# A change to a kernel

A Trainium2 kernel in raw Bass. Each change is traced through the code before it is run; then its result is given, and at the end why.

## The inputs

From the reference program:

~~~python
D_MODEL = 1024
BATCH = 1
SEQ = 1024
DEPTH = 1
CHUNK = 64
Q_BLOCK = 128
PLE_DIM = 256
D_FF = 4 * D_MODEL
EPS = 1e-6
GLA_HEADS = 4
GLA_DK = D_MODEL // 16
GLA_DV = D_MODEL // 8
GLA_GATE_RANK = 16
GLA_TAU = 16.0
GLA_WIDTH = GLA_HEADS * GLA_DV
MLA_HEADS = 8
MLA_NOPE = 64
MLA_ROPE = 32
MLA_V = 64
MLA_QK = MLA_NOPE + MLA_ROPE
MLA_Q_RANK = 256
MLA_KV_RANK = 128
MLA_WIDTH = MLA_HEADS * MLA_V
ROPE_THETA = 10000.0
D_MIX = GLA_WIDTH + MLA_WIDTH
IN_SPLITS = (GLA_HEADS * GLA_DK, GLA_HEADS * GLA_DK, GLA_WIDTH, GLA_GATE_RANK,
             GLA_WIDTH, MLA_Q_RANK, MLA_KV_RANK, MLA_ROPE)
D_IN = (GLA_HEADS * GLA_DK * 2 + GLA_WIDTH * 2 + GLA_GATE_RANK
        + MLA_Q_RANK + MLA_KV_RANK + MLA_ROPE)
POOL_WINDOWS = (2, 4, 8, 16)
N_POOL_GROUPS = len(POOL_WINDOWS)
POOL_WIDTH = D_MODEL // 2
POOL_GC = POOL_WIDTH // N_POOL_GROUPS
HEAD_DIM = 64
N_Q_HEADS = (D_MODEL // 2) // HEAD_DIM
N_KV_HEADS = 2
GROUP = N_Q_HEADS // N_KV_HEADS
WINDOW = 128
BLOCK = 128
def setup_inputs(seed=0):
    out = dict(first_inputs(seed))
    for name, value in second_inputs(seed + 1).items():
        if name != "x":
            out[name + "_2"] = value
    return out
def setup_inputs(seed=0):
    import zlib
    import numpy as np
    out = dict(_drawn_inputs(seed))
    spreads = {}
    factors = {'gla_gate_b': 2.89,
     'mla_q_norm': 6.879,
     'mla_kv_norm': 3.632,
     'qk_norm_q': 6.492,
     'qk_norm_k': 6.408,
     'ple_norm': 14.731,
     'b_ple_gate': 14.937,
     'b_in_2': 4.556,
     'attn_sinks_2': 8.0,
     'gla_gate_w2': 3.274,
     'gla_out_norm': 3.25}
    for name, (base, spread) in spreads.items():
        noise = np.random.default_rng([zlib.crc32(name.encode()), seed]).standard_normal(out[name].shape)
        drawn = base * np.exp(spread * noise) if base else spread * noise
        out[name] = __import__('jax').numpy.asarray(drawn.astype(out[name].dtype))
    for name, factor in factors.items():
        out[name] = (out[name] * factor).astype(out[name].dtype)
    return out
~~~

## The kernel

This version passes the check below. Parts that the changes do not touch are left out, as marked.

~~~python
import math
from contextlib import ExitStack
import concourse.bass as bass
import numpy as np
from concourse import mybir
F32 = mybir.dt.float32
F32R = mybir.dt.float32r
I32 = mybir.dt.int32
ACT = mybir.ActivationFunctionType
ALU = mybir.AluOpType
AX_X = mybir.AxisListType.X
P = 128
S = 1024
D = 1024
DT = D // P
HALF = 512
WIN = S // P
EPS = 1e-6
CHUNK = 64
GH, GDK, GDV, GRANK = 4, 64, 128, 16
NCH = S // CHUNK
MH, NOPE, ROPE, QKD = 8, 64, 32, 96
LEVELS = [32, 16, 8, 4, 2, 1]
PIECES = [(qt, c0, min((qt + 1) * P - c0, HALF)) for qt in range(WIN) for c0 in range(0, (qt + 1) * P, HALF)]
PIECES_T = [(half, kt, max(half * HALF, kt * P), (half + 1) * HALF - max(half * HALF, kt * P))
            for half in range(2) for kt in range(4 * half + 4)]
HD, NQ, NKV = 64, 8, 2
POOL_W = (2, 4, 8, 16)
NEG = -1e30
B_PP, B_WIN, B_WOUT, B_MLP1 = 0, 2, 18, 26
# ... lines 31 to 36 left out
def build(nc, t):
    ctx = ExitStack()
    with ctx:
        base = (nc.sbuf_base + 31) // 32 * 32
        nc.bump_sbuf(int(207.75 * 1024) + base - nc.sbuf_base)
        def at(name, shape, kb, dt=F32):
            return nc.alloc_sbuf_tensor_at(name, shape, dt, offset=base + int(kb * 1024))
        def sem(name):
            return ctx.enter_context(nc.semaphore(name))
        XB, PB, QB_, WB, TB, RB, CB = 0, 32, 96, 160, 184, 192, 204
        X = at("X", [P, DT, S], XB)
        opP_hi, opP_lo = at("opP_hi", [P, DT, S], PB, F32R), at("opP_lo", [P, DT, S], PB + 32, F32R)
        opQ_hi, opQ_lo = at("opQ_hi", [P, DT, S], QB_, F32R), at("opQ_lo", [P, DT, S], QB_ + 32, F32R)
        w_stage = at("w_stage", [P, 2, 1024], WB)
        w_hi, w_lo = at("w_hi", [P, 2, 1024], WB + 8, F32R), at("w_lo", [P, 2, 1024], WB + 16, F32R)
        T = at("T", [P, 2, S], TB)
# ... lines 53 to 56 left out
        ident = at("ident", [P, P], CB + 0.5)
        col = at("col", [P, NCOL], CB + 1)
        small = at("small", [P, 64], CB + 1.5)
        eps_c, one_c, halfpi_c = small[:, 0:1], small[:, 1:2], small[:, 2:3]
        p_hi, p_lo = at("p_hi", [P, 2, S], QB_, F32R), at("p_lo", [P, 2, S], QB_ + 8, F32R)
        p_f = at("p_f", [P, 2, S], QB_ + 16)
        ppout = at("ppout", [P, DT, S], QB_ + 32)
        Z = at("Z", [P, 16, S], QB_)
# ... lines 65 to 71 stand in the diff
        lmask = at("lmask", [P, len(LEVELS), CHUNK], RB + 9.5, I32)
        SC = at("SC", [P, 2, 2, WIN, P], PB)
        ST8 = at("ST8", [P, 2, NCH, P], PB + 16)
        KDT = at("KDT", [P, WIN, 256], PB + 32)
        QX = at("QX", [P, 2, S], PB + 40)
        SQG = at("SQG", [P, 2, S], PB + 48)
        decay = small[:, 8:40]
        head_root = [KE[h // 2][:, h % 2, :] for h in range(GH)]
        head_gate = [E[:, 0, :], E[:, 1, :], Bc[:, 0, :], Bc[:, 1, :]]
        LSQ = at("LSQ", [P, 3, S], XB)
        LRT = at("LRT", [P, 2, S], XB + 16)
        QK = at("QK", [P, 2, 2, S], XB)
        SQ = at("SQ", [P, 2, S], XB + 16)
        SW = at("SW", [P, 2, S], XB + 24)
        RR = at("RR", [P, 2, S], PB)
        CT, SN = at("CT", [P, S], PB + 8), at("SN", [P, S], PB + 12)
        PT = at("PT", [P, 4, HALF], PB + 32)
        VA = at("VA", [P, 2, WIN, P], PB + 40)
# ... lines 90 to 93 left out
        mrow = at("mrow", [P, P], QB_ + 20.5)
        pos_i = at("pos_i", [P, S], XB + 28, I32)
        ang, kf, ki = at("ang", [P, S], PB + 56), at("kf", [P, S], PB + 60), at("ki", [P, S], XB + 24, I32)
        mx8 = small[:, 40:48]
        mxb = small[:, 48:52]
        Z2 = at("Z2", [P, 10, S], QB_)
        tabC, tabS = at("tabC", [P, S], QB_ + 40), at("tabS", [P, S], QB_ + 44)
        swq = at("swq", [P, 4, S], XB + 16)
# ... lines 102 to 112 stand in the diff
        icnt = at("icnt", [P, 4, 16], CB + 1.75)
        m8, e8, d8, r8 = (small[:, 48 + 0:56], small[:, 56:64], small[:, 8:16], small[:, 16:24])
        nm8 = small[:, 24:32]
        Xre = at("Xre", [P, DT, S], PB + 32)
        ps = ctx.enter_context(nc.psum_tensor("ps", [P, 8, HALF], F32))
        def banks(a, n):
            return ps[:, a:a + n, :].rearrange("p a b -> p (a b)")
        w_landed = [sem("w_landed0"), sem("w_landed1")]
        w_hi_done, w_lo_done = sem("w_hi_done"), sem("w_lo_done")
        mm_done, evac_done = sem("mm_done"), sem("evac_done")
        operand_hi, operand_ready = sem("operand_hi"), sem("operand_ready")
        sq_done, ssq_done, stat_done, r_done = sem("sq_done"), sem("ssq_done"), sem("stat_done"), sem("r_done")
        x_landed = [sem(f"x_landed{k}") for k in range(DT)]
        x_back = [sem("x_back0"), sem("x_back1")]
        p_landed, cst_landed, ones_set = sem("p_landed"), sem("cst_landed"), sem("ones_set")
        pp_mm, pp_evac, pp_spilled = sem("pp_mm"), sem("pp_evac"), sem("pp_spilled")
        act_step, dve_step, pool_step = sem("act_step"), sem("dve_step"), sem("pool_step")
        relu_sq = sem("relu_sq")
# ... lines 131 to 143 stand in the diff
            return ap.to_broadcast(shape)
        class Link:
            def __init__(self, eng, steps):
                self.eng, self.steps, self.n = eng, steps, 0
            def __call__(self, ins):
                ins.then_inc(self.steps, 1)
                self.n += 1
                self.eng.wait_ge(self.steps, self.n)
        def tile(ap, n):
            return ap[:, n, :] if isinstance(n, int) else ap[:, bass.ds(n, 1), :].rearrange("p a b -> p (a b)")
# ... lines 154 to 168 left out
        def _(sp):
            def load(b, turn, n, slot):
                if not (isinstance(b, int) and b < 2):
                    sp.wait_ge(w_lo_done, b - 1)
                sp.dma_start(w_stage[:, slot, :], t["w_stream"][bass.ds(b * P, P), :]).then_inc(w_landed[slot], 16)
# ... lines 174 to 176 left out
            sp.wait_ge(evac_done, B_WOUT)
            def head_weights(h, slot):
                if not isinstance(h, int) or h >= 2:
                    sp.wait_ge(m["job"], h * 12 - 20)
                sp.dma_start(wq_h[:, slot, :], t["w_uq"][bass.ds(h * P, P), :]).then_inc(m[f"w{slot}"], 16)
                sp.dma_start(wk_h[:, slot, :], t["w_uk"][bass.ds(h * P, P), :]).then_inc(m[f"w{slot}"], 16)
            def swap(h, slot):
                sp.wait_ge(m["nrm"], h * 2 + 2)
                if not isinstance(h, int) or h >= 1:
                    sp.wait_ge(m["rope"], h)
                sp.dma_start(SW[64:80, :, :], QK[80:96, slot, :, :]).then_inc(m["swap"], 16)
                sp.dma_start(SW[80:96, :, :], QK[64:80, slot, :, :]).then_inc(m["swap"], 16)
# ... lines 189 to 198 left out
            def residual(k, turn, slot):
                if not isinstance(k, int):
                    sp.wait_ge(x_back[slot], turn * 16)
                sp.dma_start(tile(X, k), t["xT"][bass.ds(k * P, P), :]).then_inc(x_back[slot], 16)
# ... lines 203 to 210 left out
        def _(pool):
            link = Link(pool, pool_step)
            pool.dma_start(col[:, :], t["cols"]).then_inc(cst_landed, 16)
            pool.dma_start(ident[:, :], t["ident"]).then_inc(cst_landed, 16)
# ... lines 215 to 219 left out
            pool.memset(one_c, 1.0).then_inc(ones_set, 1)
            pool.memset(halfpi_c, math.pi / 2).then_inc(ones_set, 1)
            pool.wait_ge(pp_evac, 8)
            pool.dma_start(t["pp_spill"].rearrange("(k p) n -> p k n", p=P), ppout[:, :, :]).then_inc(pp_spilled, 16)
            pool.wait_ge(ssq_done, 9)
            pool.dma_start(gw2[0:GRANK, :], t["gw2"]).then_inc(g["w2"], 16)
            pool.dma_start(lmask[:, :, :], t["lmask"]).then_inc(g["consts"], 16)
            pool.dma_start(dmask[:, :], t["dmask"]).then_inc(g["consts"], 16)
# ... lines 228 to 233 stand in the diff
            pool.wait_ge(g["gated"], GH)
            pool.dma_start(pos_i[64:96, :], t["positions"].partition_broadcast(ROPE)).then_inc(m["misc"], 16)
            pool.wait_ge(g["fin"], GH)
            pool.memset(QK[96:97, :, 1, :], -1.0).then_inc(m["consts"], 1)
            pool.wait_ge(m["consts"], 1)
            pool.memset(VA[:, 0, :, 64:128], 1.0).then_inc(m["consts"], 1)
            pool.wait_ge(m["consts"], 2)
            pool.memset(VA[:, 1, :, 0:64], 1.0).then_inc(m["consts"], 1)
            pool.wait_ge(m["consts"], 3)
            pool.memset(mrow[0:1, 0:64], 0.0).then_inc(m["consts"], 1)
            pool.wait_ge(m["consts"], 4)
            pool.memset(mrow[0:1, 64:128], NEG).then_inc(m["consts"], 1)
            pool.wait_ge(m["sin"], 2)
            with pool.Fori(0, MH) as h:
                pool.wait_ge(m["swap"], h * 32 + 32)
                pool.tensor_tensor(SW[64:96, :, :], SW[64:96, :, :], bc(SN[64:96, :].unsqueeze(1), [ROPE, 2, S]), ALU.mult)\
                    .then_inc(m["swn"], 1)
# ... lines 251 to 253 left out
            with pool.Fori(1, DT) as i:
                pool.wait_ge(pp_used, i)
                pool.wait_ge(pp_spilled, 16)
                pool.dma_start(T[:, 1, :], t["pp_spill"][bass.ds(i * P, P), :]).then_inc(pp_back, 16)
            pool.wait_ge(x_upd, DT)
            pool.dma_start(t["x_spill"].rearrange("(k p) n -> p k n", p=P), X[:, :, :]).then_inc(s["spill"], 16)
            pool.wait_ge(mm_done, B_WIN2)
            pool.dma_start(tabC[:, :], t["tabC"]).then_inc(s["consts"], 16)
            pool.dma_start(tabS[:, :], t["tabS"]).then_inc(s["consts"], 16)
            pool.dma_start(icnt[:, :, :], t["icnt"]).then_inc(s["consts"], 16)
            pool.wait_ge(r_done, 4)
            pool.dma_start(wpool[:, :, :], t["w_pool"]).then_inc(s["consts"], 16)
            pool.wait_ge(s["spill"], 16)
            pool.memset(kpad[:, 0:P], 0.0).then_inc(s["zero"], 1)
            pool.memset(vpad[:, 0, :], 0.0).then_inc(s["zero"], 1)
            pool.memset(swk[:, :], 0.0).then_inc(s["zero"], 1)
            pool.memset(swq[:, :, :], 0.0).then_inc(s["zero"], 1)
            pool.wait_ge(s["zero"], 4)
            for z, sw, tiles in ((8, swq[:, :, :], slice(4, 8)), (9, swk[:, :].unsqueeze(1), slice(8, 9))):
                pool.wait_ge(s["z"], z)
                for a in (0, 64):
                    for u, v in ((a, a + 8), (a + 8, a)):
                        pool.dma_start(sw[u:u + 8], Z2[v:v + 8, tiles, :]).then_inc(s["swap"], 16)
            pool.wait_ge(s["swap"], 128)
            pool.wait_ge(s["consts"], 64)
            for sw, n in ((swq[:, :, :], 4), (swk[:, :].unsqueeze(1), 1)):
                pool.tensor_tensor(sw, sw, bc(tabS[:, :].unsqueeze(1), [P, n, S]), ALU.mult).then_inc(s["swn"], 1)
            pool.wait_ge(s["pool"], 4)
            pool.dma_start(mask2[:, :, :], t["mask2"]).then_inc(s["consts"], 16)
            pool.wait_ge(mm_done, B_WO2)
# ... lines 284 to 293 left out
            pool.wait_ge(mm_done, B_MLP2 + 56)
# ... lines 295 to 301 left out
        def _(act):
# ... lines 303 to 308 left out
            def settle(done=ones_set, value=4):
                act.wait_ge(done, value)
# ... lines 311 to 440 left out
            act.sem_inc(m["exp"], 2)
# ... lines 442 to 469 left out
            def mlp(b0, hi, count0, last_group_steps):
                def up(gi):
                    def body(b, turn, n, slot, split_next=True):
# ... lines 473 to 476 left out
                        act.activation(tile(hi, n), T[:, slot, :], ACT.Copy).then_inc(operand_hi, 1)
# ... lines 478 to 523 left out
            for gi in range(4):
                act.wait_ge(s["pmm"], gi + 1)
                act.activation(X[:, gi, :], banks(2 * (gi % 2), 2), ACT.Copy,
                               scale=col[:, C_POOLS + gi:C_POOLS + gi + 1]).then_inc(s["y"], 1)
            for w in range(2):
                act.wait_ge(s["vtr"], w + 1)
                act.activation(vpad[:, 1 + 4 * w:5 + 4 * w, :].rearrange("p a b -> p (a b)"), ps[:, 4 + w, :], ACT.Copy)\
                   .then_inc(s["vtc"], 1)
            act.wait_ge(s["rope"], 2)
            act.wait_ge(r_done, 4)
            def blocks_in(n, slot):
                if not isinstance(n, int) or n >= 2:
                    act.wait_ge(s["qk"], n - 1)
                cols = bass.ds(n * P, P)
# ... lines 538 to 543 stand in the diff
                    act.wait_ge(s["tra"], n * 4)
                    act.wait_ge(s["den"], n)
                for h in range(NQ):
                    act.activation(P2[:, h, :], S2[:, h, :], ACT.Exp, bias=nm8[:, h:h + 1], accum_out=d8[:, h:h + 1])\
                       .then_inc(s["exp"], 1)
                act.activation(e8, m8, ACT.Exp).then_inc(s["exp"], 1)
            def attend(n, slot, more, blocks):
                for q in range(4):
                    act.wait_ge(s["tra"], n * 4 + (q + 1))
                    if q == 0:
                        act.wait_ge(s["pv"], n + 1)
                    act.activation(PT2[:, 2 * q:2 * q + 2, :, :].rearrange("p a b c -> p (a b c)"), ps[:, 4 + q % 2, :],
                                   ACT.Copy).then_inc(s["tca"], 1)
                if more:
# ... lines 558 to 570 stand in the diff
                attend(i * 2 + 1, 1, True, True)
            attend(6, 0, True, False)
            attend(7, 1, False, False)
            def split_y(k):
                if k == 0:
                    act.wait_ge(s["y"], 4)
                if k == 4:
                    act.wait_ge(s["otc"], 9)
                act.activation(opQ_hi[:, k, :], X[:, k, :], ACT.Copy).then_inc(operand_hi, 1)
            def merged(i, first):
                for j in range(2):
                    for q in range(3):
                        o = 3 * j + q
                        next_high(i * 6 + (B_MRG + o), i * 3 + (B_MRG + o) // 2, o % 2)
                        if first and o < 2:
# ... lines 586 to 595 left out
            for k in range(DT):
                act.wait_ge(s["mrg"], k + 2)
                if k == 0:
                    act.wait_ge(mm_done, B_WO2)
                act.activation(opQ_hi[:, k, :], X[:, k, :], ACT.Copy).then_inc(operand_hi, 1)
# ... lines 601 to 628 left out
        def _(v):
# ... lines 630 to 638 left out
            def low(hi, lo, src, count, n, cbase=None):
                v.wait_ge(operand_hi, n + (count + 1))
                h = tile(hi, n).bitcast(F32)
                if cbase is None:
                    ins = v.tensor_tensor(tile(lo, n), src, h, ALU.subtract)
                else:
                    ins = v.scalar_tensor_tensor(tile(lo, n), src, one(col, n + cbase), h, ALU.mult, ALU.subtract)
# ... lines 646 to 672 left out
            def win_step(b, turn, n, slot, split_next=True):
# ... lines 674 to 676 left out
                v.tensor_tensor(tile(Z, n), banks(2 * slot, 2), R[:, :], ALU.mult).then_inc(evac_done, 1)
# ... lines 678 to 683 left out
            for z in range(3):
                v.scalar_tensor_tensor(Z[:, z, :], Z[:, z, :], col[:, C_QN + z:C_QN + z + 1], LRT[:, z // 2, :],
                                       ALU.mult, ALU.mult).then_inc(m["lat"], 1)
            stream(v, B_WIN + 8, 4, win_step, 8)
            v.wait_ge(g["logit"], 2)
            for pr in range(2):
                v.tensor_scalar(KE[0][:, pr, :], banks(4 + 2 * pr, 2), col[:, C_GATEB + pr:C_GATEB + pr + 1], None,
                                ALU.add).then_inc(g["lin"], 1)
            stream(v, B_WIN + 12, 2, win_step, 12)
            v.wait_ge(g["soft"], 1)
            kef = KE[0][:, :, :].rearrange("p a b -> p (a b)")
            v.wait_ge(g["lin"], 2)
            link(v.scalar_tensor_tensor(kef, kef, 0.0, E[:, :, :].rearrange("p a b -> p (a b)"), ALU.min, ALU.subtract))
            v.wait_ge(m["lat"], 4)
            v.wait_ge(g["cum"], 1)
            for pr in range(2):
                v.tensor_tensor_scan(Bc[:, pr, :], reset[:, :], KE[0][:, pr, :], 0.0, ALU.mult, ALU.add).then_inc(g["cum"], 1)
            v.wait_ge(g["cum"], 3)
            v.sem_inc(g["cum"], 1)
            stream(v, B_WIN + 14, 2, win_step, 14)
            v.wait_ge(evac_done, B_WOUT)
            q_t, k_t = Z[:, 4:6, :], Z[:, 6:8, :]
# ... lines 706 to 708 left out
            v.wait_ge(g["exps"], 2)
            v.scalar_tensor_tensor(QX[:, :, :].rearrange("p a b -> p (a b)"), q_t.rearrange("p a b -> p (a b)"),
                                   GDK ** -0.5, E[:, :, :].rearrange("p a b -> p (a b)"), ALU.mult, ALU.mult)\
             .then_inc(g["states"], 1)
            v.wait_ge(g["states"], 1)
            v.tensor_tensor(Ef, bc(Bf[:, :, CHUNK - 1:CHUNK], chunks), Bf, ALU.subtract).then_inc(g["kdec"], 1)
            def diagonal(hf):
                v.wait_ge(g["lmm"], hf + 1)
                v.tensor_tensor(SC[:, hf, :, :, :].rearrange("p a w t -> p (a w) t"),
                                banks(4 * hf, 4).rearrange("p (x t) -> p x t", t=P),
                                bc(dmask[:, :].unsqueeze(1), [P, 2 * WIN, P]), ALU.mult).then_inc(g["lcp"], 1)
            v.wait_ge(g["consts"], 32)
            diagonal(0)
            v.wait_ge(g["exps"], 3)
            v.tensor_tensor(KE[0][:, :, :], k_t, E[:, :, :], ALU.mult).then_inc(g["kdec"], 1)
            diagonal(1)
            for pr in range(2):
                v.memset(ST8[:, pr, 0, :], 0.0).then_inc(g["states"], 1)
            def states(pr):
                v.wait_ge(g["upd"], pr + 1)
                for c in range(NCH - 1):
                    v.wait_ge(g["states"], 3 + pr * 15 + c if c else 3)
                    bank = 4 + 2 * (c % 2) + (c // 2) // 4
                    u = ps[:, bank, ((c // 2) % 4) * P:((c // 2) % 4 + 1) * P]
                    v.scalar_tensor_tensor(ST8[:, pr, c + 1, :], ST8[:, pr, c, :], decay[:, pr * NCH + c:pr * NCH + c + 1],
                                           u, ALU.mult, ALU.add).then_inc(g["states"], 1)
            def exponents(lv):
                size = LEVELS[lv]
                nodes = 2 * S // (2 * size)
                Bn = Bc[:, :, :].rearrange("p a b -> p (a b)").rearrange("p (n s l) -> p n s l", s=2, l=size)
                En = E[:, :, :].rearrange("p a b -> p (a b)").rearrange("p (n s l) -> p n s l", s=2, l=size)
                mid = bc(Bn[:, :, 0, size - 1:size], [P, nodes, size])
                if lv:
                    v.wait_ge(g["lk"], lv)
                else:
                    v.wait_ge(g["kdec"], 2)
                v.tensor_tensor(En[:, :, 1, :], Bn[:, :, 1, :], mid, ALU.subtract).then_inc(g["lexp"], 1)
# ... lines 746 to 770 stand in the diff
            states(0)
            for lv in range(len(LEVELS)):
                if lv < last:
                    exponents(lv + 1)
                merge(lv, 0)
                if lv < last:
                    factors(lv + 1)
                merge(lv, 1)
                if lv == 0:
                    states(1)
            for h in range(GH):
                gr = Z[:, 12 + h, :]
                v.wait_ge(g["sig"], h + 1)
                v.tensor_tensor(gr, gr, head_gate[h], ALU.mult).then_inc(g["gated"], 1)
# ... lines 785 to 798 left out
            for h in range(GH):
# ... lines 800 to 803 left out
                v.tensor_tensor(gr, gr, o, ALU.mult).then_inc(g["fin"], 1)
            def normalise(h, slot):
                v.wait_ge(m["rr"], h + 1)
                for a in range(2):
                    qk = QK[0:QKD, slot, a, :]
                    gain = col[0:QKD, C_QKQ + a:C_QKQ + a + 1]
                    v.scalar_tensor_tensor(qk, qk, gain, RR[0:QKD, a, :], ALU.mult, ALU.mult).then_inc(m["nrm"], 1)
            def rotate(h, slot):
                qk = QK[rows, slot, :, :]
                v.wait_ge(m["nrm"], h * 2 + 2)
                v.wait_ge(m["swap"], h * 32 + 32)
                if isinstance(h, int) and h == 0:
                    v.wait_ge(m["sin"], 2)
                v.tensor_tensor(qk, qk, bc(CT[rows, :].unsqueeze(1), [ROPE, 2, S]), ALU.mult).then_inc(m["angle"], 1)
                v.wait_ge(m["angle"], h + 2)
                v.wait_ge(m["swn"], h + 1)
                v.tensor_tensor(qk, qk, SW[rows, :, :], ALU.add).then_inc(m["rope"], 1)
            def maximum(h, u):
                qt, c0, width = PIECES[u]
                sc = ps[:, u % 2, 0:width]
                v.wait_ge(m["scores"], h * 12 + (u + 1))
                if c0 + width == (qt + 1) * P:
                    v.memset(sc[0:64, width - 64:width], NEG).then_inc(m["corner"], 1)
                    v.wait_ge(m["corner"], h * 8 + (qt + 1))
                dst = mx8[:, qt:qt + 1] if c0 == 0 else mxb[:, qt - 4:qt - 3]
                v.tensor_reduce(dst, sc, AX_X, ALU.max).then_inc(m["red"], 1)
            def output(h, n, slot, half):
                o, sums = slice(64 * slot, 64 * slot + 64), slice(64 - 64 * slot, 128 - 64 * slot)
                v.wait_ge(m["pv"], h * 12 + (8 if half == 0 else 16))
                v.wait_ge(m["ofree"], h * 2 + (2 + half))
                v.reciprocal(T[o, half, 0:HALF], ps[sums, 4 + half, :]).then_inc(m["inv"], 1)
                v.wait_ge(m["inv"], h * 2 + (1 + half))
                dst = Z[o, 8 + n, half * HALF:(half + 1) * HALF] if isinstance(n, int) else \
                    Z[o, bass.ds(n + 8, 1), half * HALF:(half + 1) * HALF].rearrange("p a b -> p (a b)")
                v.tensor_tensor(dst, ps[o, 4 + half, :], T[o, half, 0:HALF], ALU.mult).then_inc(m["ofree"], 1)
# ... lines 839 to 843 left out
                        v.sem_inc(m["mx"], 1)
# ... lines 845 to 847 left out
                v.tensor_tensor(mx8[:, 4:8], mx8[:, 4:8], mxb, ALU.max).then_inc(m["mx"], 1)
# ... lines 849 to 935 left out
            def gate_step(b, turn, n, slot, split_next=True):
# ... lines 937 to 942 left out
                v.tensor_tensor(T[:, 0, :], T[:, 0, :], T[:, 1, :], ALU.mult).then_inc(pp_used, 1)
# ... lines 944 to 951 left out
            v.wait_ge(mm_done, B_WIN2)
            def win2_step(b, turn, n, slot, split_next=True):
                if split_next:
                    next_low(b, turn, slot)
                v.wait_ge(mm_done, b + 1)
                v.tensor_tensor(tile(Z2, n), banks(2 * slot, 2), R[:, :], ALU.mult).then_inc(evac_done, 1)
            def pooled(gi):
# ... lines 959 to 961 left out
                src, step, slot = u, 1, 0
                while step < width:
                    dst = T[:, slot, :]
                    v.tensor_copy(dst[:, 0:step], src[:, 0:step]).then_inc(dve_step, 1)
                    link.n += 1
                    link(v.tensor_tensor(dst[:, step:S], src[:, step:S], src[:, 0:S - step], ALU.add))
                    src, step, slot = dst, step * 2, 1 - slot
# ... lines 969 to 976 left out
            for n in range(0, 10, 2):
                if n:
                    if n == 2:
                        v.wait_ge(s["consts"], 64)
# ... lines 981 to 983 left out
            v.wait_ge(s["swap"], 128)
            q_z = Z2[:, 4:8, :]
            v.wait_ge(s["z"], 9)
            v.tensor_tensor(Z2[:, 8, :], Z2[:, 8, :], tabC[:, :], ALU.mult).then_inc(dve_step, 1)
            link.n += 1
            link(v.tensor_tensor(q_z, q_z, bc(tabC[:, :].unsqueeze(1), [P, 4, S]), ALU.mult))
            v.wait_ge(s["swn"], 1)
            v.tensor_tensor(q_z, q_z, swq[:, :, :], ALU.add).then_inc(s["rope"], 1)
            v.wait_ge(s["swn"], 2)
            v.tensor_tensor(kpad[:, P:P + S], Z2[:, 8, :], swk[:, :], ALU.add).then_inc(s["rope"], 1)
            v.wait_ge(s["rope"], 2)
            v.wait_ge(s["consts"], 80)
            sink = col[:, C_SINK:C_SINK + NQ]
            def shift(n, first):
                v.wait_ge(s["qk"], n + 1)
                if not isinstance(n, int) or n >= 1:
                    v.wait_ge(s["exp"], n * 9)
                mk = mask2[:, 0 if first else 1, :]
                v.scalar_tensor_tensor(S2[:, :, :], banks(0, 4).rearrange("p (h k) -> p h k", k=256), HD ** -0.5,
                                       bc(mk.unsqueeze(1), [P, NQ, 256]), ALU.mult, ALU.add).then_inc(s["sc"], 1)
                v.wait_ge(s["sc"], n * 5 + 1)
                v.tensor_reduce(m8, S2[:, :, :], AX_X, ALU.max).then_inc(s["sc"], 1)
                v.wait_ge(s["sc"], n * 5 + 2)
                v.tensor_tensor(m8, m8, sink, ALU.max).then_inc(s["sc"], 1)
                v.wait_ge(s["sc"], n * 5 + 3)
                v.tensor_scalar(nm8, m8, -1.0, None, ALU.mult).then_inc(s["sc"], 1)
                v.wait_ge(s["sc"], n * 5 + 4)
# ... lines 1011 to 1034 stand in the diff
                    n = i * 2 + j
                    for q in range(2):
                        o = 3 * j + q
                        b = i * 6 + (B_MRG + o)
                        next_low(b, None, o % 2)
                        if first and o < 2:
                            for k in range(4 * o, 4 * o + 4):
                                low(opQ_hi, opQ_lo, X[:, k, :], O_Y, k)
                        v.wait_ge(mm_done, b + 1)
                        v.wait_ge(s["mrg"], n + 1)
                        v.tensor_tensor(T[:, q, :], banks(2 * (o % 2), 2), R[:, :], ALU.mult).then_inc(evac_done, 1)
# ... lines 1046 to 1048 left out
                    v.wait_ge(mm_done, b + 1)
                    v.wait_ge(s["sig"], n * 2 + 2)
                    v.tensor_tensor(T[:, 0, :], T[:, 0, :], banks(4, 2), ALU.mult).then_inc(s["ptmp"], 1)
                    v.tensor_tensor(T[:, 1, :], T[:, 1, :], banks(6, 2), ALU.mult).then_inc(s["ptmp"], 1)
                    v.wait_ge(s["ptmp"], n * 2 + 2)
                    v.sem_inc(evac_done, 1)
# ... lines 1055 to 1062 left out
            def wo2_step(b, turn, n, slot):
                next_low(b, turn, slot)
                v.wait_ge(mm_done, b + 1)
                v.tensor_copy(tile(X, n), banks(2 * slot, 2)).then_inc(evac_done, 1)
# ... lines 1067 to 1072 left out
            v.sem_inc(ssq_done, 9)
            def scaled(k):
                v.scalar_tensor_tensor(X[:, k, :], X[:, k, :], col[:, C_MIXPOST + k:C_MIXPOST + k + 1], R[:, :],
                                       ALU.mult, ALU.mult).then_inc(s["scaled"], 1)
# ... lines 1077 to 1082 left out
            def down2():
# ... lines 1084 to 1088 left out
                v.wait_ge(mm_done, B_END)
                v.tensor_tensor(X[:, 7, :], X[:, 7, :], banks(2, 2), ALU.add).then_inc(evac_done, 1)
# ... lines 1091 to 1100 left out
        def _(pe):
# ... lines 1102 to 1134 left out
            for b in range(2):
# ... lines 1136 to 1145 left out
                pe.sem_inc(mm_done, 1)
# ... lines 1147 to 1159 left out
            pe.wait_ge(m["ln"], 2)
            pe.wait_ge(g["w2"], 16)
            for pr in range(2):
# ... lines 1163 to 1165 left out
                mm.then_inc(g["logit"], 1)
            stream(pe, B_WIN + 8, 6, w_in)
            pe.wait_ge(g["lin"], 2)
            pe.wait_ge(evac_done, B_WIN + 12)
            for w in range(WIN):
                if w >= 2:
                    pe.wait_ge(g["trc"], w - 1)
                for f in range(4):
                    mm = pe.transpose(ps[:, 4 + w % 2, f * P:(f + 1) * P], Z[:, 8 + f, w * P:(w + 1) * P], ident[:, :])
                mm.then_inc(g["tr"], 1)
            stream(pe, B_WIN + 14, 2, w_in)
            def scores(bank, par, k_src, q_src, width):
                r = slice(64 * par, 64 * par + 64)
                for pr in range(2):
                    for w in range(WIN):
                        at_ = (pr * WIN + w) * width
                        mm = pe.matmul(banks(bank, 2 * width // 64)[:, at_:at_ + width], k_src(r, pr, w), q_src(r, pr, w),
                                       start=True, stop=True)
                return mm
            pe.wait_ge(evac_done, B_WOUT)
            pe.wait_ge(g["trc"], WIN)
            for par in range(2):
                scores(4 * par, par, lambda r, pr, w: Z[r, 6 + pr, w * P:(w + 1) * P],
                       lambda r, pr, w: Z[r, 4 + pr, w * P:(w + 1) * P], P).then_inc(g["lmm"], 1)
            pe.wait_ge(g["kdec"], 2)
            pe.wait_ge(g["lcp"], 1)
            for w in range(WIN):
                if w >= 2:
                    pe.wait_ge(g["trc"], WIN + w - 1)
                for pr in range(2):
                    mm = pe.transpose(ps[:, w % 2, pr * P:(pr + 1) * P], KE[0][:, pr, w * P:(w + 1) * P], ident[:, :])
                mm.then_inc(g["tr"], 1)
            pe.wait_ge(g["trc"], 2 * WIN)
            pe.wait_ge(g["lcp"], 2)
            def updates(pr):
                for c in range(NCH):
                    toks = slice(64 * (c % 2), 64 * (c % 2) + 64)
                    bank = 4 + 2 * (c % 2) + (c // 2) // 4
                    for hp in range(2):
                        h = 2 * pr + hp
                        mm = pe.matmul(ps[64 * hp:64 * hp + 64, bank, ((c // 2) % 4) * P:((c // 2) % 4 + 1) * P],
                                       KDT[toks, c // 2, h * 64:(h + 1) * 64], VT[toks, c // 2, h * P:(h + 1) * P],
                                       start=True, stop=True)
# ... lines 1209 to 1222 stand in the diff
            pe.wait_ge(g["lcp"], 2 + 2 * len(LEVELS))
            pe.wait_ge(g["states"], 3 + 30)
            def outputs(h):
                pr, r = h // 2, slice(64 * (h % 2), 64 * (h % 2) + 64)
                for w in range(WIN):
                    dst = banks(2 * h, 2)[:, w * P:(w + 1) * P]
                    pe.matmul(dst, VT[:, w, h * P:(h + 1) * P], SC[:, h % 2, pr, w, :], start=True, stop=False)
                    for x in range(2):
                        c = 2 * w + x
                        mm = pe.matmul(dst[:, 64 * x:64 * x + 64], ST8[r, pr, c, :], QX[r, pr, c * 64:(c + 1) * 64],
# ... lines 1233 to 1247 left out
            pe.wait_ge(g["ln"], GH)
# ... lines 1249 to 1251 left out
            def make(h, slot, j):
                bank, cols = 6 + j % 2, slice(j % 2 * HALF, (j % 2 + 1) * HALF)
                job(h * 12 + j)
                if j == 0:
                    pe.wait_ge(m[f"w{slot}"], (h - slot) * 16 + 32)
                    if not isinstance(h, int) or h >= 1:
                        pe.wait_ge(m["st"], h * 12 - 11)
                        pe.wait_ge(m["pv"], h * 12 - 8)
# ... lines 1260 to 1275 left out
            def scores_of(h, slot, u):
                qt, c0, width = PIECES[u]
                if u == 0:
                    pe.wait_ge(m["rope"], h + 1)
                pe.wait_ge(m["red"], h * 12 + (u + 1))
                pe.matmul(ps[:, u % 2, 0:width], QK[0:QKD, slot, 0, qt * P:(qt + 1) * P],
                          QK[0:QKD, slot, 1, c0:c0 + width], start=True, stop=True).then_inc(m["scores"], 1)
            def maxima(h, more, r):
                g = h * 12 + (12 + (10 if more else 0) + r)
                job(g)
                pe.wait_ge(m["mx"], h * 2 + (r + 1))
# ... lines 1287 to 1289 left out
            def scores_t(h, slot, more, u):
                half, kt, q0, width = PIECES_T[u]
# ... lines 1292 to 1300 left out
            def values(h, slot, u):
                half, kt, q0, width = PIECES_T[u]
# ... lines 1303 to 1308 left out
            def head(h, slot, more):
                if isinstance(h, int) and h == 0:
                    pe.wait_ge(m["consts"], 5)
# ... lines 1312 to 1323 left out
            pe.sem_inc(m["st"], 1)
            pe.sem_inc(m["pv"], 4)
# ... lines 1326 to 1328 left out
            pe.sem_inc(m["job"], 2)
# ... lines 1330 to 1334 left out
            pe.wait_ge(m["exp"], 12 * MH + 2)
# ... lines 1336 to 1353 left out
            for gi in range(4):
# ... lines 1355 to 1360 left out
                mm.then_inc(s["pmm"], 1)
            pe.wait_ge(s["z"], 10)
            for w in range(2):
                for x in range(4):
                    mm = pe.transpose(ps[:, 4 + w, x * P:(x + 1) * P], Z2[:, 9, (4 * w + x) * P:(4 * w + x + 1) * P], ident[:, :])
                mm.then_inc(s["vtr"], 1)
            pe.wait_ge(s["vtc"], 2)
            pe.wait_ge(s["zero"], 2)
            pe.wait_ge(s["y"], 4)
            def scores2(n, slot):
                pe.wait_ge(s["blk"], n * 2 + 2)
                if not isinstance(n, int) or n >= 1:
                    pe.wait_ge(s["sc"], n * 5 - 4)
                for par in range(2):
                    for i in range(4):
                        h = 4 * par + i
# ... lines 1377 to 1419 stand in the diff
                    for q in range(2):
                        o = 3 * j + q
                        b = i * 6 + (B_MRG + o)
                        dense(opP_hi, opP_lo, None)(b, None, None, o % 2)
                    o = 3 * j + 2
                    b = i * 6 + (B_MRG + o)
                    pe.wait_ge(w_lo_done, b + 1)
                    pe.wait_ge(s["mrg"], i * 2 + (j + 1))
                    product(4, o % 2, wcols, opQ_hi, opQ_lo, range(4), lambda k: O_Y + k + 1)
                    product(6, o % 2, lambda x: wcols(x + 4), opQ_hi, opQ_lo, range(4, 8), lambda k: O_Y + k + 1)\
                        .then_inc(mm_done, 1)
            stream(pe, B_WO2, 8, dense(opQ_hi, opQ_lo, lambda k: O_WO2 + k + 1))
            statistic(4)
            def first_up(up):
# ... lines 1434 to 1445 left out
                pe.sem_inc(stat_done, 1)
                mm.then_inc(mm_done, 1)
# ... lines 1448 to 1451 left out
def _layout(i):
    c = np.ascontiguousarray
    f = {k: np.asarray(v) for k, v in i.items()}
    def blocks(w):
        k, n = w.shape
        return w.reshape(k // P, P, n // P, P).transpose(2, 1, 0, 3).reshape(n // P * P, k // P * P)
    w_in = f["w_in"][0]
    q, k, v, low, r, cq, ckv, kr = np.split(w_in, np.cumsum([256, 256, 512, 16, 512, 256, 128]), axis=1)
    z = np.zeros((D, 48), np.float32)
    misc = np.concatenate([low, z, kr, z[:, :32]], axis=1)
    wp = f["w_ple_proj"][0]
    pp = [wp[:, b * 512:(b + 1) * 512].reshape(2, P, 4, P).transpose(1, 2, 0, 3).reshape(P, 1024) for b in range(2)]
    w_out = f["w_out"][0]
    w_out = np.concatenate([w_out[512:], w_out[:512]], axis=0)
    def mlp(up, down):
        u, out = blocks(up), []
        for gi in range(4):
            out += [u[gi * 1024:(gi + 1) * 1024], blocks(down[gi * 1024:(gi + 1) * 1024])]
        return out
# ... lines 1471 to 1477 stand in the diff
    stream = np.concatenate(
        pp + [blocks(np.concatenate([cq, ckv, misc, q, k, v, r], axis=1)), blocks(w_out)]
        + mlp(f["w_mlp_up"][0], f["w_mlp_down"][0]) + [blocks(f["w_ple_gate"][0])]
        + [blocks(np.concatenate([w2[:, :512], q2, w2[:, 1024:1280]], axis=1))] + merge
        + [blocks(f["w_out_2"][0])] + mlp(f["w_up_2"][0], f["w_down_2"][0]), axis=0)
    def vec(a):
        a = a.reshape(-1)
        if a.size % P:
            a = np.concatenate([a, np.zeros(P - a.size % P, a.dtype)])
        return a.reshape(-1, P).T
    b2 = f["b_in_2"][0]
    bq = b2[512:1024].reshape(2, 4, 64).transpose(1, 0, 2).reshape(-1)
    cols = np.concatenate(
# ... lines 1491 to 1497 left out
    lmask = np.zeros((P, len(LEVELS), CHUNK), np.int32)
    for lv, size in enumerate(LEVELS):
# ... lines 1500 to 1536 left out
~~~

## The check

Each version is built for the chip and then run in the instruction-level simulator with its race detector on. The run must end, and the outputs must be finite and agree with the reference within bounds. A version can fail by a data race, a semaphore race, a deadlock, NaN or inf, wrong values, a read of memory that it has not written, or a refusal by the build. The simulator fills memory that was never written with NaN and refuses most reads of bytes that still belong to an earlier tile.

## Change 1, to the kernel above

~~~diff
--- before.py
+++ after.py
@@ -65,7 +65,7 @@
         VT = at("VT", [P, WIN, 512], XB)
         Bc, E = at("Bc", [P, 2, S], XB + 16), at("E", [P, 2, S], XB + 24)
         KE = [at("KE0", [P, 2, S], TB), at("KE1", [P, 2, S], QB_ + 32)]
-        QE = [at("QE0", [P, S], QB_ + 40), at("QE1", [P, S], QB_ + 44)]
+        QE = [at("QE0", [P, 2, WIN, 2, CHUNK], QB_ + 40), at("QE1", [P, 2, WIN, 2, CHUNK], PB + 48)]
         reset = at("reset", [P, S], RB + 4)
         gw2 = at("gw2", [P, 256], RB + 8)
         dmask = at("dmask", [P, P], RB + 9)
@@ -102,11 +102,12 @@
         swk = at("swk", [P, S], QB_ + 48)
         kpad = at("kpad", [P, P + S], QB_ + 52)
         vpad = at("vpad", [P, WIN + 1, P], QB_ + 56.5)
-        O2 = at("O2", [P, 512], QB_ + 61)
         S2 = at("S2", [P, NQ, 256], QB_)
         P2 = at("P2", [P, NQ, 256], QB_ + 8)
         PT2 = at("PT2", [P, NQ, 2, P], QB_ + 40)
+        DG = at("DG", [P, NQ, P], TB + 4)
         kb2 = at("kb2", [P, 2, 256], QB_ + 48)
+        vb2 = at("vb2", [P, 2, 2, P], QB_ + 61)
         mask2 = at("mask2", [P, 2, 256], TB)
         qb2 = at("qb2", [P, 2, 4, P], RB + 8)
         wpool = at("wpool", [P, 4, P], RB + 4)
@@ -131,13 +132,13 @@
         pp_back, gated, pp_used, x_upd = sem("pp_back"), sem("gated"), sem("pp_used"), sem("x_upd")
         y_stored = sem("y_stored")
         g = {n: sem("gla_" + n) for n in (
-            "consts", "w2", "logit", "lin", "soft", "cum", "exps", "kdec", "ln", "tr", "trc", "upd", "states",
+            "consts", "w2", "zero", "logit", "lin", "soft", "cum", "exps", "kdec", "ln", "tr", "trc", "upd", "states",
             "lexp", "lq", "lk", "lmm", "lcp", "out", "oraw", "sq", "nst", "rn", "sig", "gated", "fin")}
         m = {n: sem("mla_" + n) for n in (
             "w0", "w1", "wv", "misc", "consts", "stat", "r", "lat", "angle", "sin", "job", "jev", "sq", "rr", "nrm",
             "swap", "swn", "rope", "scores", "corner", "red", "mx", "st", "exp", "pv", "inv", "ofree", "krot", "ln")}
         s = {n: sem("swa_" + n) for n in (
-            "consts", "z", "pool", "ptmp", "pmm", "y", "vtr", "vtc", "zero", "swap", "rope", "swn", "blk", "qk", "sc", "mx",
+            "consts", "z", "pool", "ptmp", "pmm", "y", "vtr", "vtc", "zero", "swap", "rope", "swn", "blk", "vb", "qk", "sc", "mx",
             "exp", "den", "tra", "tca", "pv", "on", "otr", "otc", "spill", "sig", "mrg", "mt", "sqsum", "scaled")}
         fin, x2_spilled = sem("fin"), sem("x2_spilled")
         def bc(ap, shape):
@@ -228,6 +229,10 @@
             pool.wait_ge(stat_done, 1)
             link(pool.memset(reset[:, :], 1.0))
             pool.memset(reset[:, :].rearrange("p (c k) -> p c k", k=CHUNK)[:, :, 0:1], 0.0).then_inc(g["cum"], 1)
+            pool.wait_ge(g["tr"], WIN)
+            pool.memset(QE[0][:, :, :, :, :], 0.0).then_inc(g["zero"], 1)
+            pool.wait_ge(mm_done, B_WOUT)
+            pool.memset(QE[1][:, :, :, :, :], 0.0).then_inc(g["zero"], 1)
             pool.wait_ge(evac_done, B_WOUT)
             pool.dma_start(wv_m[:, :], t["w_uv"]).then_inc(m["wv"], 16)
             pool.dma_start(freq[64:96, :], t["freq"]).then_inc(m["misc"], 16)
@@ -538,6 +543,11 @@
                 settle()
                 act.activation(qb2[:, slot, :, :], Z2[:, 4:8, cols], ACT.Copy).then_inc(s["blk"], 1)
                 act.activation(kb2[:, slot, :], kpad[:, bass.ds(n * P, 2 * P)], ACT.Copy).then_inc(s["blk"], 1)
+            def values_in(n, slot):
+                if not isinstance(n, int) or n >= 2:
+                    act.wait_ge(s["pv"], n)
+                settle()
+                act.activation(vb2[:, slot, :, :], vpad[:, bass.ds(n, 2), :], ACT.Copy).then_inc(s["vb"], 1)
             def weights(n):
                 act.wait_ge(s["mx"], n + 1)
                 if not isinstance(n, int) or n >= 1:
@@ -558,13 +568,19 @@
                     weights(n + 1)
                 if blocks:
                     blocks_in(n + 2, slot)
-                act.wait_ge(s["otr"], n + 2)
+                act.wait_ge(s["pv"], n + 2)
                 settle()
-                act.activation(X[:, 4:8, bass.ds(n * P, P)], ps[:, 6, :].rearrange("p (a b) -> p a b", a=4), ACT.Copy)\
+                act.activation(X[:, 4:8, bass.ds(n * P, P)], ps[:, 6 + slot, :].rearrange("p (a b) -> p a b", a=4), ACT.Copy)\
                    .then_inc(s["otc"], 1)
+                if blocks:
+                    values_in(n + 2, slot)
             act.sem_inc(s["otc"], 1)
             blocks_in(0, 0)
             blocks_in(1, 1)
+            act.wait_ge(s["vtc"], 2)
+            act.wait_ge(s["zero"], 4)
+            values_in(0, 0)
+            values_in(1, 1)
             weights(0)
             with act.Fori(0, 3) as i:
                 attend(i * 2, 0, True, True)
@@ -746,25 +762,35 @@
                 v.tensor_tensor(En[:, :, 0, :], mid, Bn[:, :, 0, :], ALU.subtract).then_inc(g["lexp"], 1)
             def factors(lv):
                 size = LEVELS[lv]
-                En = E[:, :, :].rearrange("p a b -> p (a b)").rearrange("p (n s l) -> p n s l", s=2, l=size)
-                qn = q_t.rearrange("p a b -> p (a b)").rearrange("p (n s l) -> p n s l", s=2, l=size)
                 v.wait_ge(g["exps"], 4 + lv)
                 if lv == 0:
                     v.wait_ge(g["tr"], 2 * WIN)
                 if lv >= 2:
-                    v.wait_ge(g["lmm"], 2 * lv)
-                v.scalar_tensor_tensor(QE[lv % 2][:, :].rearrange("p (n l) -> p n l", l=size), qn[:, :, 1, :],
-                                       GDK ** -0.5, En[:, :, 1, :], ALU.mult, ALU.mult).then_inc(g["lq"], 1)
-                v.tensor_tensor(KE[lv % 2][:, :, :], k_t, E[:, :, :], ALU.mult).then_inc(g["lk"], 1)
-            def merge(lv, par):
+                    v.wait_ge(g["lmm"], 1 + lv)
+                else:
+                    v.wait_ge(g["zero"], 2)
+                for par in range(2):
+                    r = slice(64 * par, 64 * par + 64)
+                    dst = QE[lv % 2][r, :, :, par, :].rearrange("p a w t -> p (a w) t").rearrange("p x (n l) -> p x n l", l=size)
+                    qh = q_t[r].rearrange("p a b -> p (a b)").rearrange("p (x n s l) -> p x n s l", x=2 * WIN, s=2, l=size)
+                    eh = E[r, :, :].rearrange("p a b -> p (a b)").rearrange("p (x n s l) -> p x n s l", x=2 * WIN, s=2, l=size)
+                    v.scalar_tensor_tensor(dst, qh[:, :, :, 1, :], GDK ** -0.5, eh[:, :, :, 1, :], ALU.mult, ALU.mult)\
+                     .then_inc(g["lq"], 1)
+                left = lambda ap: ap.rearrange("p a b -> p (a b)").rearrange("p (n s l) -> p n s l", s=2, l=size)[:, :, 0, :]
+                if lv == 1:
+                    v.tensor_tensor(KE[1][:, :, :], k_t, E[:, :, :], ALU.mult).then_inc(g["lk"], 1)
+                else:
+                    v.tensor_tensor(left(KE[lv % 2][:, :, :]), left(k_t), left(E[:, :, :]), ALU.mult).then_inc(g["lk"], 1)
+            def merge(lv, pr):
                 size = LEVELS[lv]
-                v.wait_ge(g["lmm"], 3 + 2 * lv + par)
-                v.wait_ge(g["lcp"], 2 + 2 * lv + par)
-                right = SC[:, par, :, :, :].rearrange("p b w t -> p (b w) t").rearrange(
-                    "p x (n s l) -> p x n s l", s=2, l=size)[:, :, :, 1, :]
-                msk = bc(lmask[:, lv:lv + 1, :].rearrange("p a (n l) -> p a n l", l=size), [P, 2 * WIN, CHUNK // size, size])
-                v.copy_predicated(right, msk, banks(2 * par, 2).rearrange("p (x n l) -> p x n l", x=2 * WIN, l=size))\
-                 .then_inc(g["lcp"], 1)
+                v.wait_ge(g["lmm"], 3 + lv)
+                v.wait_ge(g["lcp"], 2 + 2 * lv + pr)
+                right = SC[:, :, pr, :, :].rearrange("p b w (n s l) -> p b w n s l", s=2, l=size)[:, :, :, :, 1, :]
+                msk = lmask[:, lv, :].rearrange("p (n l) -> p n l", l=size)
+                src = banks(2 * pr, 2).rearrange("p (w b n l) -> p b w n l", w=WIN, b=2, l=size)
+                for par in range(2):
+                    ins = v.copy_predicated(right[:, par], bc(msk.unsqueeze(1), [P, WIN, CHUNK // size, size]), src[:, par])
+                ins.then_inc(g["lcp"], 1)
             last = len(LEVELS) - 1
             exponents(0)
             factors(0)
@@ -1011,24 +1037,19 @@
                 v.tensor_tensor(m8, sink, m8, ALU.subtract).then_inc(s["mx"], 1)
             def reciprocals(n):
                 v.wait_ge(s["exp"], n * 9 + 9)
-                if not isinstance(n, int) or n >= 1:
-                    v.wait_ge(s["on"], n)
                 v.tensor_tensor(r8, d8, e8, ALU.add).then_inc(s["sc"], 1)
                 v.wait_ge(s["sc"], n * 5 + 5)
                 v.reciprocal(r8, r8).then_inc(s["den"], 1)
-            def output2(n):
                 v.wait_ge(s["den"], n + 1)
-                v.wait_ge(s["pv"], n + 2)
-                v.wait_ge(s["otr"], n + 1)
-                v.tensor_tensor(O2[:, :].rearrange("p (h d) -> p h d", d=HD), ps[:, 7, :].rearrange("p (h d) -> p h d", d=HD),
-                                bc(r8.unsqueeze(2), [P, NQ, HD]), ALU.mult).then_inc(s["on"], 1)
+                if not isinstance(n, int) or n >= 1:
+                    v.wait_ge(s["tra"], n * 4)
+                v.tensor_tensor(DG[:, :, :], bc(ident[:, :].unsqueeze(1), [P, NQ, P]), bc(r8.unsqueeze(2), [P, NQ, P]),
+                                ALU.mult).then_inc(s["on"], 1)
             shift(0, True)
             reciprocals(0)
             with v.Fori(0, 7) as i:
                 shift(i + 1, False)
-                output2(i)
                 reciprocals(i + 1)
-            output2(7)
             v.sem_inc(s["mrg"], 1)
             def merged(i, first):
                 for j in range(2):
@@ -1209,14 +1230,15 @@
                 mm.then_inc(g["upd"], 1)
             updates(0)
             for lv in range(len(LEVELS)):
-                pe.wait_ge(g["lq"], lv + 1)
+                pe.wait_ge(g["lq"], 2 * lv + 2)
                 pe.wait_ge(g["lk"], lv + 1)
-                for par in range(2):
+                for pr in range(2):
                     if lv:
-                        pe.wait_ge(g["lcp"], 1 + 2 * lv + par)
-                    scores(2 * par, par, lambda r, pr, w: KE[lv % 2][r, pr, w * P:(w + 1) * P],
-                           lambda r, pr, w: QE[lv % 2][r, pr * HALF + w * 64:pr * HALF + (w + 1) * 64], 64)\
-                        .then_inc(g["lmm"], 1)
+                        pe.wait_ge(g["lcp"], 1 + 2 * lv + pr)
+                    for w in range(WIN):
+                        mm = pe.matmul(banks(2 * pr, 2)[:, w * P:(w + 1) * P], KE[lv % 2][:, pr, w * P:(w + 1) * P],
+                                       QE[lv % 2][:, pr, w, :, :], start=True, stop=True)
+                mm.then_inc(g["lmm"], 1)
                 if lv == 0:
                     pe.wait_ge(g["states"], 18)
                     updates(1)
@@ -1377,43 +1399,34 @@
                         mm = pe.matmul(banks(0, 4)[:, h * 256:(h + 1) * 256], qb2[64 * par:64 * par + 64, slot, i, :],
                                        kb2[64 * par:64 * par + 64, slot, :], start=True, stop=True)
                 mm.then_inc(s["qk"], 1)
-            def outputs_t(n):
-                pe.wait_ge(s["on"], n + 1)
-                pe.wait_ge(s["otc"], n + 1)
-                for f in range(4):
-                    mm = pe.transpose(ps[:, 6, f * P:(f + 1) * P], O2[:, f * P:(f + 1) * P], ident[:, :])
-                mm.then_inc(s["otr"], 1)
             def attend(n, slot, first, more):
                 if more:
                     scores2(n + 1, 1 - slot)
-                if not first:
-                    outputs_t(n - 1)
-                pe.wait_ge(s["exp"], n * 9 + 9)
+                pe.wait_ge(s["on"], n + 1)
                 for q in range(4):
                     if not first or q >= 2:
                         pe.wait_ge(s["tca"], n * 4 + (q - 1))
                     for x in range(4):
-                        mm = pe.transpose(ps[:, 4 + q % 2, x * P:(x + 1) * P], P2[:, 2 * q + x // 2, x % 2 * P:(x % 2 + 1) * P],
-                                          ident[:, :])
+                        h, kt = 2 * q + x // 2, x % 2
+                        mm = pe.matmul(ps[:, 4 + q % 2, x * P:(x + 1) * P], P2[:, h, kt * P:(kt + 1) * P], DG[:, h, :],
+                                       start=True, stop=True)
                     mm.then_inc(s["tra"], 1)
                 pe.wait_ge(s["tca"], n * 4 + 4)
-                if not first:
-                    pe.wait_ge(s["on"], n)
-                for h in range(NQ):
+                pe.wait_ge(s["vb"], n + 1)
+                if not isinstance(n, int) or n >= 2:
+                    pe.wait_ge(s["otc"], n - 1 + 1)
+                for grp in range(2):
                     for kt in range(2):
-                        mm = pe.matmul(ps[:, 7, h * HD:(h + 1) * HD], PT2[:, h, kt, :],
-                                       vpad[:, bass.ds(n + kt, 1), (h // 4) * HD:(h // 4 + 1) * HD].rearrange("p a b -> p (a b)"),
-                                       start=(kt == 0), stop=(kt == 1))
+                        mm = pe.matmul(ps[64 * grp:64 * grp + 64, 6 + slot, :], vb2[:, slot, kt, 64 * grp:64 * grp + 64],
+                                       PT2[:, 4 * grp:4 * grp + 4, kt, :], start=(kt == 0), stop=(kt == 1))
                 mm.then_inc(s["pv"], 1)
             pe.sem_inc(s["pv"], 1)
-            pe.sem_inc(s["otr"], 1)
             scores2(0, 0)
             attend(0, 0, True, True)
             with pe.Fori(0, 3) as i:
                 attend(i * 2 + 1, 1, False, True)
                 attend(i * 2 + 2, 0, False, True)
             attend(7, 1, False, False)
-            outputs_t(7)
             pe.wait_ge(s["sc"], 40)
             with pe.Fori(0, 4) as i:
                 for j in range(2):
@@ -1471,7 +1484,8 @@
     w2 = f["w_in_2"][0]
     q2 = w2[:, 512:1024].reshape(D, 2, 4, 64).transpose(0, 2, 1, 3).reshape(D, 512)
     gates = blocks(w2[:, 1280:])
-    br = blocks(np.concatenate([f["w_branch_pool_2"][0], f["w_branch_attn_2"][0]], axis=0))
+    attn = f["w_branch_attn_2"][0].reshape(2, 4, 64, D).transpose(1, 0, 2, 3).reshape(512, D)
+    br = blocks(np.concatenate([f["w_branch_pool_2"][0], attn], axis=0))
     merge = []
     for n in range(8):
         merge += [gates[n * P:(n + 1) * P], gates[(8 + n) * P:(9 + n) * P], br[n * P:(n + 1) * P]]
~~~

### Trace

1. Hunks in order.
   - QE0 and QE1 become [P,2,8,2,64] (8 KiB) at QB_+40 and PB+48.
   - O2 goes. DG (4 KiB) appears at TB+4, and vb2 (2 KiB) at QB_+61.
   - Semaphores g["zero"] and s["vb"] are new.
   - Pool zeroes both QE tiles.
   - Act gains `values_in`. Its evacuation waits on pv and reads bank 6+slot.
   - Vector `factors` and `merge` are rewritten, and lq and lmm counts change. `output2` becomes a DG product, and the wait on `on` before r8 goes.
   - PE level products become K=128 with a zero-padded operand. Attention transposes become products with DG, PV writes transposed output, and `outputs_t` goes.
   - The host permutes the attention rows of the branch weight.

2. QE0 space. QB_+40..48 is Z tiles 10 and 11, the v projections. PE transposes tiles 8..11, and `mm.then_inc(g["tr"], 1)` reaches 8 on the last window. Pool waits `g["tr"], WIN` before its memset. MATMULs complete in program order, so all reads of those tiles are over.

3. QE1 space. PB+48..56 was opP_lo and is also SQG. The memset waits `mm_done, B_WOUT` = 18, the last w_in product. Could SQG be written while level 5 reads QE1? SQG holds squares of the outputs, and PE starts `outputs` after `g["lcp"]` 14, hence after level 5. The squaring lines are left out, but their input does not exist earlier. Early weight DMAs (wq_h, wv_m) already had to avoid SQG.

4. Zero blocks. For par=0, `dst` is rows 0..63, column block 0 of every window; for par=1, rows 64..127, block 1. Size 32: q is x=16, n=2, s=2, l=32, and dst is [64,16,2,32]. Size 1: x=16, n=64, l=1. All 64 columns are rewritten each level and the off-diagonal blocks stay zero. Both memsets give zero=2, which vector awaits in `factors(0)` and `factors(1)`.

5. Could 0 times NaN appear? KE rows of the other head are k times an exponential, finite. For levels 0, 2..5 only left positions are written. Right positions hold old k·E products: KE0 from the kdec product, KE1 from the full write at level 1. They affect output partitions that the mask does not select.

6. Level counts. Diagonals leave lmm=2 and level lv leaves 3+lv. `factors(2)` waits 3, level 0 finished, before touching KE0 and QE0; `factors(5)` waits 6, level 3 finished. `merge(lv, pr)` waits 3+lv and lcp 2+2lv+pr. PE at level 1 waits lcp 3 and 4, level 5 waits 11 and 12, which are merge(4,0) and merge(4,1). PE waits lq 2·lv+2, matching two increments per level. lcp ends at 14. Vector's `factors(lv+1)` between the two merges needs lmm lv+2, already reached, so there is no cycle.

7. Merge layout. PE writes window w at columns 128w as (par, 64). `src` reads (w b n l), 8·2·64 = 1024. `right[:, par]`, mask and `src[:, par]` all have shape [P,8,64/size,size]. Only the second `copy_predicated` increments lcp. Is the first covered? The Trainium skill, in its PSUM page, calls the VectorE queue strict FIFO, and in its VectorE page has the next operation wait for the pipe to empty; the writes are disjoint and neither consumes the other. The second completion therefore follows the first. Whether the race detector credits this is the residual doubt.

8. DG. TB+4..8 is T[:,1,:]; mask2 takes only TB..TB+2. Pooling's T use precedes the first qk on PE and in vector order. Vector's merge writes T only after `mm_done` of a merge block, issued by PE after attend(7). DG(n) waits `s["tra"], n*4`, the last reads of DG(n-1). It reads r8 after den n+1, and ident stays intact.

9. Removed `on` wait before r8. PE waits on n+1 before its products. These raise tra to 4(n+1), which act awaits in `weights(n+1)`. Vector awaits exp 9(n+1)+9 before its next r8 write. That chain orders the old read against the new write.

10. P2 read. The direct exp wait left PE, but `on` n+1 is raised after vector saw exp 9n+9. The product gives P2[q,k]·r[q] at [k,q]. q=0 covers heads 0,1 with kt 0,1, matching PT2[:,0:2].

11. vb2. It occupies O2's bytes after vpad (56.5+4.5=61). `values_in(0)` waits vtc 2 and zero 4, so vpad slots 0..8 are ready. `values_in(2)` waits pv 2, attend(0) finished; `values_in(7)`, in attend(5), waits pv 7. The last slice is vpad[7:9]. PE waits vb n+1, eight increments in all. Opening opQ_lo writes await act's split, after pv 9.

12. PV banks. Each output is 64 partitions × 512 columns, one bank. The groups use different quadrants, and kt 0 starts, kt 1 accumulates. Attend 2 waits otc 2: initial 1 plus attend 0's evacuation. Attend 7 waits 7, attend 5's. Merge products on banks 6,7 need operand_hi for X tiles 4..7, after otc 9. Banks 4,5 are covered by tca, banks 0..3 by `s["sc"], 40`, eight turns of five.

13. Cycle check at n=3. PE issues scores2(4) after blk 10 and sc 16. Vector shift(4) feeds mx 5. Act weights(4) waits tra 16 and den 4. PE's PV needs vb 4 from attend(1), and act then sees pv 5. Every step relies on an earlier one.

14. Layout of values. Evacuated tile 4+i holds row 64·grp+d of head 4·grp+i. The host's reshape(2,4,64,D).transpose(1,0,2,3) gives (i,grp,d), the same. The q blocks already use `h = 4 * par + i`, so sinks and masks keep their heads.

15. Forecast. The riskiest accesses are QE1 over opP_lo, closed by `pool.wait_ge(mm_done, B_WOUT)`, and the unincremented first predicated copy, closed by vector order. No printed line leads to a failure; left-out act lines could hold a stale lmm count, but that cannot carry the verdict. A pass is expected.

Verdict before the run: it passes the check (chance of passing: 77 in 100).

### Result

The version passed the check.

## Why change 1 passed

A near version read memory that it had not written, or went out of bounds:

~~~text
RuntimeError: Attempt to read data for sbuf tensor KE1_74 (id: 31) accessed memory that's potentially conflicting with
  - Z_69 (line 43, 
~~~

From that version to this one:

~~~diff
--- before.py
+++ after.py
@@ -106,5 +106,5 @@
         P2 = at("P2", [P, NQ, 256], QB_ + 8)
         PT2 = at("PT2", [P, NQ, 2, P], QB_ + 40)
-        DG = at("DG", [P, NQ, P], QB_ + 16)
+        DG = at("DG", [P, NQ, P], TB + 4)
         kb2 = at("kb2", [P, 2, 256], QB_ + 48)
         vb2 = at("vb2", [P, 2, 2, P], QB_ + 61)
@@ -544,4 +544,5 @@
                 act.activation(qb2[:, slot, :, :], Z2[:, 4:8, cols], ACT.Copy).then_inc(s["blk"], 1)
                 act.activation(kb2[:, slot, :], kpad[:, bass.ds(n * P, 2 * P)], ACT.Copy).then_inc(s["blk"], 1)
+            def values_in(n, slot):
                 if not isinstance(n, int) or n >= 2:
                     act.wait_ge(s["pv"], n)
@@ -566,4 +567,6 @@
                 if more:
                     weights(n + 1)
+                if blocks:
+                    blocks_in(n + 2, slot)
                 act.wait_ge(s["pv"], n + 2)
                 settle()
@@ -571,8 +574,12 @@
                    .then_inc(s["otc"], 1)
                 if blocks:
-                    blocks_in(n + 2, slot)
+                    values_in(n + 2, slot)
             act.sem_inc(s["otc"], 1)
             blocks_in(0, 0)
             blocks_in(1, 1)
+            act.wait_ge(s["vtc"], 2)
+            act.wait_ge(s["zero"], 4)
+            values_in(0, 0)
+            values_in(1, 1)
             weights(0)
             with act.Fori(0, 3) as i:
@@ -771,5 +778,8 @@
                      .then_inc(g["lq"], 1)
                 left = lambda ap: ap.rearrange("p a b -> p (a b)").rearrange("p (n s l) -> p n s l", s=2, l=size)[:, :, 0, :]
-                v.tensor_tensor(left(KE[lv % 2][:, :, :]), left(k_t), left(E[:, :, :]), ALU.mult).then_inc(g["lk"], 1)
+                if lv == 1:
+                    v.tensor_tensor(KE[1][:, :, :], k_t, E[:, :, :], ALU.mult).then_inc(g["lk"], 1)
+                else:
+                    v.tensor_tensor(left(KE[lv % 2][:, :, :]), left(k_t), left(E[:, :, :]), ALU.mult).then_inc(g["lk"], 1)
             def merge(lv, pr):
                 size = LEVELS[lv]
~~~

The weakest place is KE1's first use. It lies at `QB_ + 32`, over Z tiles 8 and 9. Every level's products on PE read all of `KE[lv % 2][:, pr, w * P:(w + 1) * P]`, right key positions included, although the merge wants only the left ones. At level 1 the size is 16, so a left-only write would leave half of KE1's columns as Z's bytes.

The near version wrote `left(KE[lv % 2][:, :, :])` at every level. Its message names a read of `KE1_74` that conflicts with `Z_69`, which fits those unwritten right positions; the message does not print the reading instruction, so the products on PE are the likely reader.

This version has `if lv == 1:` and writes all of `KE[1][:, :, :]`. Levels 3 and 5 may then write left only, since the right positions already hold KE1's finite values. KE0 needs no such branch, because the kdec product fills `KE[0][:, :, :]` before level 0.

The deciding rule is the checker's, as the message and the check state it: most reads of bytes that still belong to an earlier tensor are refused, this one among them. DG's address and the `values_in` order also differ, but the message names neither.

The trace in hindsight. The forecast was right. Step 5 decided it: it found "KE1 from the full write at level 1" and KE0's kdec product. It asked only about NaN, however, not about bytes that still belong to Z, and step 15 ranked QE1 and the first predicated copy as riskier.

Step 7 gives the skill only in part. The VectorE page does have the next operation wait for the pipe to empty, but it adds that a next operation that is not held starts earlier. Strict FIFO and disjoint writes remain as its support. The pass settles its doubt about the race detector for this run, not for the chip.

Step 3's words on wq_h and wv_m rest on left-out placements; its squaring lines and step 15's stale-count remark also rest on left-out code. The other counts, recomputed, hold.

To carry over. When a change narrows a write to the positions that matter, check whether the reader still takes the whole tile, and for each alternating buffer over another tensor's bytes find its own first full write.
